# Slot-class split, on-chip transposes in the triangular solve, and start-up and priority rework in a two-layer four-branch trunk kernel

A Trainium2 kernel in Tile, reviewed for correctness before it was run.

## The reference

~~~python
import math
import jax, jax.numpy as jnp
from jax import lax
import numpy as np
D_MODEL = 2048
BATCH = 1
SEQ = 256
DEPTH = 2
CHUNK = 64
NORM_EPS = 1e-6
ROPE_THETA = 500000.0
N_BRANCH = 4
BRANCH_W = D_MODEL // 2
GLA_HEADS = 4
GLA_DK = BRANCH_W // 2 // GLA_HEADS
GLA_DV = BRANCH_W // GLA_HEADS
GLA_RANK = 16
GLA_TAU = 16.0
DSA_HEADS = 8
DSA_HD = BRANCH_W // DSA_HEADS
DSA_ROT = DSA_HD // 4
IDX_HEADS = 8
IDX_HD = 64
IDX_ROT = IDX_HD // 4
TOPK_MAX = 256
DSA_QBLOCK = 64
RWKV_HD = 64
RWKV_HEADS = BRANCH_W // RWKV_HD
RWKV_DECAY_RANK = 96
RWKV_A_RANK = 96
RWKV_DECAY_SCALE = 0.606531
RWKV_GN_EPS = 64e-5
RWKV_KK_EPS = 1e-12
SGU_CHUNK = 128
SGU_GROUPS = 8
SGU_GW = BRANCH_W // SGU_GROUPS
SGU_LN_EPS = 1e-5
A_COLS = (GLA_HEADS * GLA_DK, GLA_HEADS * GLA_DK, BRANCH_W, GLA_RANK, BRANCH_W)
B_COLS = (BRANCH_W, BRANCH_W, BRANCH_W, IDX_HEADS * IDX_HD, IDX_HD, IDX_HEADS, BRANCH_W)
C_COLS = (BRANCH_W, BRANCH_W, BRANCH_W, RWKV_DECAY_RANK, RWKV_A_RANK, BRANCH_W)
D_COLS = (2 * BRANCH_W, BRANCH_W)
GROUP_COLS = (sum(A_COLS), sum(B_COLS), sum(C_COLS), sum(D_COLS), N_BRANCH * D_MODEL)
N_IN_COLS = sum(GROUP_COLS)
kernel_name = "hybrid_gla_dsa_rwkv7_sgu_gated_merge"
F32 = jnp.float32
def _split(t, sizes):
    return jnp.split(t, np.cumsum(sizes)[:-1].tolist(), axis=-1)
def _rmsnorm(x, g):
    x32 = x.astype(F32)
    y = x32 * lax.rsqrt(jnp.mean(x32 * x32, axis=-1, keepdims=True) + NORM_EPS)
    return (y * g.astype(F32)).astype(x.dtype)
def _layernorm(x, g, b, eps):
    x32 = x.astype(F32)
    mu = jnp.mean(x32, axis=-1, keepdims=True)
    xc = x32 - mu
    var = jnp.mean(xc * xc, axis=-1, keepdims=True)
    return xc * lax.rsqrt(var + eps) * g.astype(F32) + b.astype(F32)
def _rope_tables(positions, rot_dim):
    inv = ROPE_THETA ** (-jnp.arange(0, rot_dim, 2, dtype=F32) / rot_dim)
    ang = positions.astype(F32)[..., None] * inv
    return jnp.cos(ang), jnp.sin(ang)
def _partial_rope(t, cos, sin):
    half = cos.shape[-1]
    t32 = t.astype(F32)
    x1, x2, rest = t32[..., :half], t32[..., half:2 * half], t32[..., 2 * half:]
    c, s = cos[:, :, None, :], sin[:, :, None, :]
    return jnp.concatenate([x1 * c - x2 * s, x2 * c + x1 * s, rest], axis=-1).astype(t.dtype)
def _token_shift(t):
    return jnp.pad(t[:, :-1], ((0, 0), (1, 0), (0, 0)))
def _gla_branch(q, k, v, g_lr, gate, w_g2, b_g, head_g):
    bsz, seq, _ = q.shape
    nc = seq // CHUNK
    log_a = jax.nn.log_sigmoid((g_lr @ w_g2 + b_g).astype(F32)) / GLA_TAU
    def chunks(t, hd):
        return t.astype(F32).reshape(bsz, nc, CHUNK, GLA_HEADS, hd).swapaxes(0, 1)
    qc = chunks(q, GLA_DK) * GLA_DK ** -0.5
    kc, lc = chunks(k, GLA_DK), chunks(log_a, GLA_DK)
    vc = chunks(v, GLA_DV)
    def step(state, inp):
        q_c, k_c, v_c, l_c = inp
        cum = jnp.cumsum(l_c, axis=1)
        total = cum[:, -1]
        k_dec = k_c * jnp.exp(total[:, None] - cum)
        state = state * jnp.exp(total)[..., None] + jnp.einsum('bchk,bchv->bhkv', k_dec, v_c)
        out = jnp.einsum('bchk,bhkv->bchv', q_c, state)
        return state, out
    state0 = jnp.zeros((bsz, GLA_HEADS, GLA_DK, GLA_DV), F32)
    _, o = lax.scan(step, state0, (qc, kc, vc, lc))
    o = o.swapaxes(0, 1).reshape(bsz, seq, GLA_HEADS, GLA_DV)
    o = _rmsnorm(o, head_g)
    return o.reshape(bsz, seq, BRANCH_W) * jax.nn.silu(gate.astype(F32))
def _dsa_branch(q, k, v, iq, ik, iw, gate, cos_a, sin_a, cos_i, sin_i):
    bsz, seq, _ = q.shape
    topk = min(TOPK_MAX, seq // 4)
    q = _partial_rope(q.reshape(bsz, seq, DSA_HEADS, DSA_HD), cos_a, sin_a)
    k = _partial_rope(k.reshape(bsz, seq, DSA_HEADS, DSA_HD), cos_a, sin_a)
    v = v.reshape(bsz, seq, DSA_HEADS, DSA_HD)
    iq = _partial_rope(iq.reshape(bsz, seq, IDX_HEADS, IDX_HD), cos_i, sin_i)
    ik = _partial_rope(ik[:, :, None, :], cos_i, sin_i)[:, :, 0]
    iw = iw.astype(F32) * (IDX_HEADS * IDX_HD) ** -0.5
    nqb = seq // DSA_QBLOCK
    key_chunk = jnp.arange(seq) // CHUNK
    def blocks(t):
        return t.reshape(bsz, nqb, DSA_QBLOCK, *t.shape[2:]).swapaxes(0, 1)
    def attend(args):
        qb, iqb, iwb, q0 = args
        rel = jax.nn.relu(jnp.einsum('bqhd,bsd->bqhs', iqb, ik).astype(F32))
        score = jnp.einsum('bqh,bqhs->bqs', iwb, rel)
        q_chunk = (q0 + jnp.arange(DSA_QBLOCK)) // CHUNK
        admissible = key_chunk[None, :] <= q_chunk[:, None]
        score = jnp.where(admissible[None], score, -jnp.inf)
        top_val, top_idx = lax.top_k(score, topk)
        valid = jnp.isfinite(top_val)
        k_sel = jax.vmap(lambda t, i: t[i])(k, top_idx)
        v_sel = jax.vmap(lambda t, i: t[i])(v, top_idx)
        logits = jnp.einsum('bqhd,bqkhd->bqhk', qb, k_sel).astype(F32) * DSA_HD ** -0.5
        logits = jnp.where(valid[:, :, None, :], logits, -jnp.inf)
        probs = jax.nn.softmax(logits, axis=-1)
        return jnp.einsum('bqhk,bqkhd->bqhd', probs, v_sel.astype(F32))
    starts = jnp.arange(nqb, dtype=jnp.int32) * DSA_QBLOCK
    o = lax.map(attend, (blocks(q), blocks(iq), blocks(iw), starts))
    o = o.swapaxes(0, 1).reshape(bsz, seq, BRANCH_W)
    return o * jax.nn.silu(gate.astype(F32))
def _rwkv7_branch(c, mu, w0, w_w2, a0, w_a2, k_k, k_a, r_k, lnx_g, lnx_b):
    bsz, seq, _ = c.shape
    c = c.astype(F32)
    c = c + (_token_shift(c) - c) * mu.astype(F32)
    r, k, v, w_lr, a_lr, gate = _split(c, C_COLS)
    w_log = -RWKV_DECAY_SCALE * jax.nn.sigmoid(w0 + jnp.tanh(w_lr) @ w_w2.astype(F32))
    a = jax.nn.sigmoid(a0 + a_lr @ w_a2.astype(F32))
    kk = k * k_k
    k = k * (1.0 + (a - 1.0) * k_a)
    def heads(t):
        return t.reshape(bsz, seq, RWKV_HEADS, RWKV_HD)
    r, k, v, w_log, a, kk = (heads(t) for t in (r, k, v, w_log, a, kk))
    kk = kk * lax.rsqrt(jnp.sum(kk * kk, axis=-1, keepdims=True) + RWKV_KK_EPS)
    def step(state, inp):
        r_t, w_t, k_t, v_t, kk_t, a_t = inp
        sa = jnp.einsum('bhvk,bhk->bhv', state, -kk_t)
        state = (state * w_t[:, :, None, :]
                 + sa[..., None] * (kk_t * a_t)[:, :, None, :]
                 + v_t[..., None] * k_t[:, :, None, :])
        return state, jnp.einsum('bhvk,bhk->bhv', state, r_t)
    xs = tuple(jnp.moveaxis(t, 1, 0) for t in (r, jnp.exp(w_log), k, v, kk, a))
    state0 = jnp.zeros((bsz, RWKV_HEADS, RWKV_HD, RWKV_HD), F32)
    _, y = lax.scan(step, state0, xs)
    y = jnp.moveaxis(y, 0, 1)
    y = _layernorm(y, lnx_g.reshape(RWKV_HEADS, RWKV_HD), lnx_b.reshape(RWKV_HEADS, RWKV_HD), RWKV_GN_EPS)
    y = y + jnp.sum(r * k * r_k.astype(F32), axis=-1, keepdims=True) * v
    return y.reshape(bsz, seq, BRANCH_W) * jax.nn.silu(gate)
def _sgu_branch(z, gate, ln_g, ln_b, w_s, b_s):
    bsz, seq, _ = z.shape
    z = jax.nn.gelu(z.astype(F32), approximate=False)
    u, v = jnp.split(z, 2, axis=-1)
    v = _layernorm(v, ln_g, ln_b, SGU_LN_EPS)
    nch = seq // SGU_CHUNK
    v = v.reshape(bsz, nch, SGU_CHUNK, SGU_GROUPS, SGU_GW)
    pos_chunk = jnp.arange(SGU_CHUNK) // CHUNK
    mask = pos_chunk[None, :] <= pos_chunk[:, None]
    ws = jnp.where(mask[None], w_s.astype(F32), 0.0)
    sv = jnp.einsum('gij,bcjgd->bcigd', ws, v) + b_s.astype(F32).T[None, None, :, :, None]
    return u * sv.reshape(bsz, seq, BRANCH_W) * jax.nn.silu(gate.astype(F32))
def setup_inputs(seed: int = 0) -> dict:
    key = jax.random.key(seed)
    ks = jax.random.split(key, 32)
    L, W = DEPTH, BRANCH_W
    def nrm(k, shape, scale):
        return jax.random.normal(k, shape, F32) * scale
    def gain(k, shape):
        return 1.0 + nrm(k, shape, 0.1)
    positions = (jax.random.randint(ks[1], (BATCH, 1), 0, 4096) * CHUNK
                 + jnp.arange(SEQ)[None, :]).astype(jnp.int32)
    return {
        "x": nrm(ks[0], (BATCH, SEQ, D_MODEL), 1.0),
        "positions": positions,
        "norm_pre": gain(ks[2], (L, D_MODEL)),
        "norm_post": gain(ks[3], (L, D_MODEL)),
        "w_in": nrm(ks[4], (L, D_MODEL, N_IN_COLS), D_MODEL ** -0.5),
        "gla_w_g2": nrm(ks[5], (L, GLA_RANK, GLA_HEADS * GLA_DK), GLA_RANK ** -0.5),
        "gla_b_g": 0.5 + nrm(ks[6], (L, GLA_HEADS * GLA_DK), 0.1),
        "gla_head_g": gain(ks[7], (L, GLA_DV)),
        "rwkv_mu": jax.random.uniform(ks[8], (L, sum(C_COLS)), F32),
        "rwkv_w0": nrm(ks[9], (L, W), 1.0),
        "rwkv_w_w2": nrm(ks[10], (L, RWKV_DECAY_RANK, W), 0.5 * RWKV_DECAY_RANK ** -0.5),
        "rwkv_a0": nrm(ks[11], (L, W), 0.5),
        "rwkv_w_a2": nrm(ks[12], (L, RWKV_A_RANK, W), 0.5 * RWKV_A_RANK ** -0.5),
        "rwkv_k_k": 0.85 + nrm(ks[13], (L, W), 0.05),
        "rwkv_k_a": gain(ks[14], (L, W)),
        "rwkv_r_k": nrm(ks[15], (L, RWKV_HEADS, RWKV_HD), 0.1),
        "rwkv_lnx_g": gain(ks[16], (L, W)),
        "rwkv_lnx_b": nrm(ks[17], (L, W), 0.02),
        "sgu_ln_g": gain(ks[18], (L, W)),
        "sgu_ln_b": nrm(ks[19], (L, W), 0.02),
        "sgu_w_s": nrm(ks[20], (L, SGU_GROUPS, SGU_CHUNK, SGU_CHUNK), SGU_CHUNK ** -0.5),
        "sgu_b_s": gain(ks[21], (L, SGU_GROUPS, SGU_CHUNK)),
        "w_proj": nrm(ks[22], (L, N_BRANCH, W, D_MODEL), W ** -0.5),
        "w_out": nrm(ks[23], (L, D_MODEL, D_MODEL), D_MODEL ** -0.5),
    }
def reference(x, positions, norm_pre, norm_post, w_in, gla_w_g2, gla_b_g, gla_head_g,
              rwkv_mu, rwkv_w0, rwkv_w_w2, rwkv_a0, rwkv_w_a2, rwkv_k_k, rwkv_k_a, rwkv_r_k,
              rwkv_lnx_g, rwkv_lnx_b, sgu_ln_g, sgu_ln_b, sgu_w_s, sgu_b_s, w_proj, w_out):
    bsz, seq, _ = x.shape
    cos_a, sin_a = _rope_tables(positions, DSA_ROT)
    cos_i, sin_i = _rope_tables(positions, IDX_ROT)
    for l in range(DEPTH):
        h = _rmsnorm(x, norm_pre[l])
        p = h @ w_in[l]
        pa, pb, pc, pd, pm = _split(p, GROUP_COLS)
        ya = _gla_branch(*_split(pa, A_COLS), gla_w_g2[l], gla_b_g[l], gla_head_g[l])
        yb = _dsa_branch(*_split(pb, B_COLS), cos_a, sin_a, cos_i, sin_i)
        yc = _rwkv7_branch(pc, rwkv_mu[l], rwkv_w0[l], rwkv_w_w2[l], rwkv_a0[l], rwkv_w_a2[l],
                           rwkv_k_k[l], rwkv_k_a[l], rwkv_r_k[l], rwkv_lnx_g[l], rwkv_lnx_b[l])
        yd = _sgu_branch(*_split(pd, D_COLS), sgu_ln_g[l], sgu_ln_b[l], sgu_w_s[l], sgu_b_s[l])
        ys = jnp.stack([ya, yb, yc, yd], axis=2).astype(x.dtype)
        proj = jnp.einsum('bsgw,gwd->bsgd', ys, w_proj[l])
        gates = jax.nn.sigmoid(pm.reshape(bsz, seq, N_BRANCH, D_MODEL).astype(F32))
        merged = jnp.einsum('bsgd,bsgd->bsd', gates, proj.astype(F32)).astype(x.dtype)
        x = x + _rmsnorm(merged @ w_out[l], norm_post[l])
    return x
_drawn_inputs = setup_inputs
def setup_inputs(seed=0):
    import zlib
    import numpy as np
    out = dict(_drawn_inputs(seed))
    spreads = {}
    factors = {'rwkv_k_k': 5.764, 'rwkv_lnx_b': 4.299, 'sgu_ln_b': 6.08}
    for name, (base, spread) in spreads.items():
        noise = np.random.default_rng([zlib.crc32(name.encode()), seed]).standard_normal(out[name].shape)
        drawn = base * np.exp(spread * noise) if base else spread * noise
        out[name] = __import__('jax').numpy.asarray(drawn.astype(out[name].dtype))
    for name, factor in factors.items():
        out[name] = (out[name] * factor).astype(out[name].dtype)
    return out
~~~

## The kernel before

This version passed the check below.

Parts that the change does not touch are left out, as marked.

~~~python
from contextlib import ExitStack
import numpy as np
import concourse.bass as bass
import concourse.tile as tile
from concourse import mybir
F32 = mybir.dt.float32
F32R = mybir.dt.float32r
I32 = mybir.dt.int32
AF = mybir.ActivationFunctionType
OP = mybir.AluOpType
AX = mybir.AxisListType
PSUM = bass.MemoryType.PSUM
DRAM = bass.MemoryType.DRAM
DM, SEQ, DEPTH, W = 2048, 256, 2, 1024
KT = DM // 128
EPS = 1e-6
DECAY = 0.606531
NEG, HIT, THR, BIG = -3.0e38, -3.4e38, -3.2e38, -1.0e30
TWO_PI = (6.28125, 0.0019350051879882812, 3.019916050561733e-07)
RAW_BUFS, SPLIT_BUFS = 3, 3
A0, B0, C0, D0, M0 = 0, 3088, 7768, 12056, 15128
def r_(a, n):
# ... lines 23 to 54 left out
def pack_stream(w_in, w_proj, w_out, depth=DEPTH):
    parts = []
    for l in range(depth):
        for kind, g, cols in blocks():
            src = {"in": w_in[l], "out": w_out[l], "proj": None if g is None else w_proj[l, g]}[kind]
            s = np.concatenate([src[:, a:b] for a, b in cols], axis=1) if len(cols) > 1 else src[:, cols[0][0]:cols[0][1]]
            k, n = s.shape[0] // 128, s.shape[1]
            rk = per_dma(n)
            parts.append(s.reshape(k // rk, rk, 128, n).transpose(0, 2, 1, 3).reshape(-1))
    return np.concatenate(parts)
NPCOL = 106
def pack_small(i, depth=DEPTH):
    f = lambda n: np.asarray(i[n])
    cols = []
    for l in range(depth):
# ... lines 70 to 73 left out
        big = np.concatenate([mu[:3072], mu[3264:]]).reshape(4, 8, 128).transpose(2, 1, 0).reshape(128, 32)
        cols.append(np.concatenate([
            cm(f("norm_pre")[l]), big, pad, cm(f("rwkv_k_k")[l]), cm(f("rwkv_k_a")[l]), cm(f("rwkv_r_k")[l].reshape(-1)),
            cm(f("rwkv_lnx_g")[l]), cm(f("rwkv_lnx_b")[l]), f("sgu_b_s")[l].T, np.zeros((128, 8), np.float32)], axis=1))
    pcol = np.stack(cols)
    w2 = np.stack([np.concatenate([f("rwkv_w_w2"), f("rwkv_w0")[:, None]], axis=1),
                   np.concatenate([f("rwkv_w_a2"), f("rwkv_a0")[:, None]], axis=1)], axis=2)[:depth]
    wg2 = np.concatenate([f("gla_w_g2"), f("gla_b_g")[:, None]], axis=1)[:depth]
    wst = f("sgu_w_s").transpose(0, 3, 1, 2)[:depth]
    rows = np.concatenate([f("gla_head_g"), f("sgu_ln_g"), f("sgu_ln_b"), f("norm_post"),
                           f("sgu_b_s").reshape(-1, 1024)], axis=1)[:depth]
    c = np.arange(128)
# ... lines 86 to 92 left out
        np.broadcast_to(inv, (128, 16))], axis=1).astype(np.float32)
    con = np.ascontiguousarray
    return {"pcol": con(pcol), "w2": con(w2), "wg2": con(wg2), "wst": con(wst), "rows": con(rows), "cst": con(cst)}
NCST = 128 * 4 + 2 + 16
class Trunk:
    def __init__(self, ctx, tc, ins, out, depth=DEPTH, dbg=None):
        self.ctx, self.tc, self.nc, self.i, self.out, self.depth = ctx, tc, tc.nc, ins, out, depth
        self.dbg = dbg
        self.sb = ctx.enter_context(tc.tile_pool(name="sb", bufs=1))
        self.ps = ctx.enter_context(tc.tile_pool(name="ps", bufs=4, space=PSUM))
        self.dr = ctx.enter_context(tc.tile_pool(name="dr", bufs=1, space=DRAM))
        self.off = 0
        self.BUFS = {"s8": 2, "c8": 6, "tt": 1, "ev": 2, "t2": 8, "s1": 5, "xT": 16, "Y": 2, "c1": 2, "bs": 2, "SP": 2, "zz": 3}
    def t(self, cls, shape, name, dt=F32, bufs=None):
        return self.sb.tile(shape, dt, name=name, tag=cls, bufs=bufs or self.BUFS[cls])
    def one(self, shape, name, dt=F32, bufs=1):
        return self.sb.tile(shape, dt, name=name, tag=name, bufs=bufs)
    def pm(self, shape, name="mx", tag="mx"):
        return self.ps.tile(shape, F32, name=name, tag=tag, bufs=2)
    def pc(self, shape, name):
        return self.pm(shape, name, "mc")
    def act(self, out, in_, f=AF.Copy, **kw):
        self.nc.scalar.activation(out, in_, f, **kw)
    def tt(self, out, a, b, op, eng=None):
        (eng or self.nc.vector).tensor_tensor(out, a, b, op)
    def ts(self, out, a, s1, op0, s2=None, op1=None):
        if s2 is None:
            self.nc.vector.tensor_scalar(out, a, s1, None, op0=op0)
        else:
            self.nc.vector.tensor_scalar(out, a, s1, s2, op0=op0, op1=op1)
    def stt(self, out, a, s, b, op0, op1, **kw):
        self.nc.vector.scalar_tensor_tensor(out, a, s, b, op0=op0, op1=op1, **kw)
    def mm(self, out, lhsT, rhs, start=True, stop=True, **kw):
        self.nc.tensor.matmul(out, lhsT, rhs, start=start, stop=stop, **kw)
    def tr(self, out, in_):
        n = in_.shape[0]
        self.nc.tensor.transpose(out, in_, self.ident[:n, :n])
    def dump(self, name, ap):
        if self.dbg is not None and name in self.dbg:
            self.nc.gpsimd.dma_start(self.dbg[name], ap)
    def rsqrt(self, out, in_, scale, eps):
        n = in_.shape[1]
        self.ts(out, in_, scale, OP.mult, eps, OP.add)
        self.nc.gpsimd.tensor_tensor(out, out, self.mhalf[:, :n], OP.pow)
    def weights(self, nk, width, apart=(), shift=0):
        n = 2048 // (2 * width)
# ... lines 139 to 142 left out
        for q in range(nk // rk):
            raw = self.one([128, rk, width], "raw", bufs=RAW_BUFS)
            nc.sync.dma_start(raw, bass.AP(tensor=ws.tensor, offset=ws.offset + self.off,
                                           ap=[[rk * width, 128], [width, rk], [1, width]]))
            self.off += 128 * rk * width
            for b in range(rk):
                if q * rk + b in apart:
                    if m % n == 0:
                        own = self.t("c8", [128, n, 2, width], "wown", F32R)
                    wh, wl = own[:, m % n, 0, :], own[:, m % n, 1, :]
                    m += 1
# ... lines 154 to 159 left out
    def product(self, xT, nk, width, apart=(), alone=()):
        pa = [self.ps.tile([128, width], F32, name=f"mm{t}", tag="mm", bufs=4) for t in range(2)]
# ... lines 162 to 188 left out
    def product_cm(self, xT, nk, width, shift=16):
        pa = [self.ps.tile([128, 2, 256], F32, name=f"mc{t}", tag="mm", bufs=4) for t in range(width // 256)]
# ... lines 191 to 193 left out
    def product_both(self, xT, nk):
        pa, pb = (self.ps.tile([128, 2, 256], F32, name=f"mb{t}", tag="mm", bufs=4) for t in range(2))
# ... lines 196 to 198 left out
        return pa, pb
    def split_T(self, dst, ps, scale=None):
        if scale is None:
            self.act(dst[:, 0, :], ps)
            self.tt(dst[:, 1, :], ps, dst[:, 0, :].bitcast(F32), OP.subtract)
        else:
            self.act(dst[:, 0, :], ps, scale=scale)
            self.stt(dst[:, 1, :], ps, scale, dst[:, 0, :].bitcast(F32), OP.mult, OP.subtract)
    def to_T(self, tiles, y, n, scale=None):
        for j0 in range(0, n, 2):
            m = min(2, n - j0)
# ... lines 210 to 231 left out
    def consts(self):
# ... lines 233 to 240 left out
        self.mhalf = self.one([128, 16], "mhalf")
        nc.gpsimd.memset(self.mhalf, -0.5)
        self.inner = self.one([128, 256], "inner")
        nc.gpsimd.memset(self.inner, 1.0)
        nc.gpsimd.memset(self.inner[:, 0:256:64], 0.0)
    def rope_tables(self):
        nc = self.nc
        inv = self.inv
        pi = self.t("c1", [128, 2], "posi", I32)
        nc.scalar.dma_start(pi, self.i["positions"].rearrange("b (t p) -> p (b t)", p=128))
        pf = self.t("c1", [128, 2], "posf")
        nc.vector.tensor_copy(pf, pi)
        ang, n1, n2, tmp = (self.t("s1", [128, 2, 16], n) for n in ("ang", "n1", "n2", "rtmp"))
        for t in range(2):
            self.ts(ang[:, t, :], inv, pf[:, t:t + 1], OP.mult)
# ... lines 256 to 260 left out
        rnd(n1, ang, i2 / 4096.0)
        self.stt(tmp, n1, -4096.0 * 2.0 * np.pi, ang, OP.mult, OP.add)
        rnd(n2, tmp, i2)
        for c in TWO_PI:
            self.stt(ang, n1, -4096.0 * c, ang, OP.mult, OP.add)
            self.stt(ang, n2, -c, ang, OP.mult, OP.add)
        rnd(n2, ang, i2)
        for c in TWO_PI:
            self.stt(ang, n2, -c, ang, OP.mult, OP.add)
        lim = 3.1415925
        self.ts(ang, ang, lim, OP.min, -lim, OP.max)
        self.sin, self.cos = (self.one([128, 2, 16], n) for n in ("sin", "cos"))
        self.act(self.sin, ang, AF.Sin)
        self.ts(tmp, ang, -1.0, OP.mult)
        self.tt(tmp, tmp, ang, OP.max)
        self.ts(tmp, tmp, -1.0, OP.mult, float(np.float32(np.pi / 2)), OP.add)
        self.act(self.cos, tmp, AF.Sin)
        self.dump("cos", self.cos)
        self.dump("sin", self.sin)
    def load_x(self, src):
        X = []
        for t in range(2):
            x = self.t("s8", [128, DM], f"x{t}")
            for c in range(2):
                (self.nc.sync if c else self.nc.scalar).dma_start(x[:, c * 1024:(c + 1) * 1024], src[t, :, c * 1024:(c + 1) * 1024])
            X.append(x)
        return X
    def norm(self, x, h):
        ss = self.one([128, 4], "ss", bufs=2)
        for c in range(4):
            junk = self.t("t2", [128, 512], "junk")
            self.act(junk, x[:, c * 512:(c + 1) * 512], AF.Square, accum_out=ss[:, c:c + 1])
        s1 = self.one([128, 1], "ss1", bufs=2)
        self.nc.vector.tensor_reduce(s1, ss, AX.X, OP.add)
        self.rsqrt(s1, s1, 1.0 / DM, EPS)
        for c in range(4):
            if c % 2:
                self.act(h[:, c], x[:, c * 512:(c + 1) * 512], scale=s1)
            else:
                self.ts(h[:, c], x[:, c * 512:(c + 1) * 512], s1, OP.mult)
    def pre(self, H):
        xT = [self.t("xT", [128, 2, 256], "xT", F32R) for _ in range(KT)]
        for t in range(2):
            for j in range(0, KT, 4):
                ps = self.pm([128, 4, 128], "trT")
                for b in range(4):
                    self.tr(ps[:, b, :], H[t][:, j // 4, b * 128:(b + 1) * 128])
                for b in range(4):
                    s = self.pcol[:, j + b:j + b + 1]
                    hi, lo = (xT[j + b][:, a, t * 128:(t + 1) * 128] for a in range(2))
                    self.act(hi, ps[:, b, :], scale=s)
                    self.stt(lo, ps[:, b, :], s, hi.bitcast(F32), OP.mult, OP.subtract)
        return xT
    def layer(self, l, H, src):
        nc, i = self.nc, self.i
        self.pcol = self.one([128, NPCOL], "pcol", bufs=2)
        nc.scalar.dma_start(self.pcol, i["pcol"][l])
        self.l = l
        self.xT = self.pre(H)
        if l == 0:
            self.rope_tables()
        self.small()
        self.c_begin()
        for p in range(8):
            self.c_pair(p)
        self.c_solve()
        ys = {g: [] for g in range(4)}
        self.c_chain(ys[2])
        self.b_index()
        for p in range(4):
            self.b_pair(p, ys[1])
        self.m2 = [self.t("c8", [128, DM], "m2") for _ in range(2)]
        self.mT = []
        self.merge(2, ys, True)
        self.a_decay()
        for j in range(2):
            ga = self.gate(512)
            for h in (2 * j, 2 * j + 1):
                self.a_head(h, ga[:, :, (h % 2) * 256:(h % 2) * 256 + 256], ys[0])
        self.merge(1, ys)
        self.d_mixer(ys[3])
        self.merge(0, ys)
        self.merge(3, ys, last=True)
        return self.finish(src, last=l == self.depth - 1)
    def gate(self, n):
        pa = self.product(self.xT, KT, n)
        g = self.t("ev", [128, 2, n], "gate")
        for t in range(2):
            self.gate_of(g[:, t, :], pa[t])
        return g
    def gate_of(self, out, ps):
        self.act(out, ps, AF.Tanh, scale=0.5)
        self.stt(out, out, 1.0, ps, OP.add, OP.mult)
    def small(self):
        nc, l = self.nc, self.l
        pa = self.product(self.xT, KT, 280, range(9), range(9))
        s = self.t("ev", [128, 2, 280], "small")
        for t in range(2):
            self.act(s[:, t, :], pa[t])
        self.w2 = self.t("s8", [97, 2, 1024], "w2")
        for a, b in ((0, 96), (96, 97)):
            nc.scalar.dma_start(self.w2[a:b], self.i["w2"][l, a:b])
        ps = self.pm([128, 2, 256], "trS")
        for j in range(2):
            for t in range(2):
                self.tr(ps[0:96, j, t * 128:(t + 1) * 128], s[:, t, j * 96:(j + 1) * 96])
        c = self.t("t2", [96, 2, 257], "lrc")
        nc.gpsimd.memset(c[:, :, 0:1], 0.0)
        self.act(c[:, :, 1:257], ps[0:96])
        d = self.t("t2", [96, 2, 256], "lrd")
        self.tt(d, c[:, :, 0:256], c[:, :, 1:257], OP.subtract)
        wT, aT = self.one([97, 256], "wT"), self.one([97, 256], "aT")
        nc.gpsimd.memset(wT, 1.0)
        nc.gpsimd.memset(aT, 1.0)
        self.stt(wT[0:96], d[:, 0, :], self.pcol[0:96, 48:49], c[:, 0, 1:257], OP.mult, OP.add)
        self.act(wT[0:96], wT[0:96], AF.Tanh)
        self.stt(aT[0:96], d[:, 1, :], self.pcol[0:96, 49:50], c[:, 1, 1:257], OP.mult, OP.add)
        self.wT, self.aT = wT, aT
        pg = self.pm([128, 256], "pg")
        for t in range(2):
            self.tr(pg[0:16, t * 128:(t + 1) * 128], s[:, t, 192:208])
        self.gT = self.one([17, 256], "gT")
        nc.gpsimd.memset(self.gT, 1.0)
        self.act(self.gT[0:16], pg[0:16])
        ik = s[:, :, 208:272].rearrange("p t (h d) -> p t h d", h=1)
        self.rope(ik, 8, 1, 2)
        ikd = self.t("s1", [128, 2, 2, 64], "ikd")
        nc.vector.tensor_copy(ikd, s[:, :, 208:272].unsqueeze(2).to_broadcast([128, 2, 2, 64]))
        pk = self.pm([128, 256], "pk")
        for t in range(2):
            self.tr(pk[:, t * 128:(t + 1) * 128], ikd[:, t].rearrange("p a d -> p (a d)"))
        self.ikT = self.one([128, 2, 256], "ikT")
        nc.gpsimd.memset(self.ikT, 0.0)
        for a in range(2):
            self.act(self.ikT[a * 64:a * 64 + 64, a, :], pk[a * 64:a * 64 + 64])
        self.iw = self.one([128, 2, 8], "iw")
        self.ts(self.iw, s[:, :, 272:280], 512.0 ** -0.5, OP.mult)
    def zero_padded(self, name):
        z = self.t("zz", [128, 2, 4, 2, 64], name)
        self.nc.gpsimd.memset(z, 0.0)
        return z
    def c_pair(self, p):
        nc, pc = self.nc, self.pcol
        pa = self.product_cm(self.xT, KT, 512)
        c = self.t("ev", [128, 4, 257], "cc")
# ... lines 406 to 419 left out
        P = self.one([128, 4, 65], "P", bufs=2)
        nc.gpsimd.memset(P[:, :, 0:1], 1.0)
        self.act(P[:, :, 1:65], sg.rearrange("p (c t) -> p c t", c=4), AF.Exp, scale=-DECAY)
        nc.gpsimd.tensor_copy(self.pend[:, p, :], P[:, :, 64])
        pinv = self.t("s1", [128, 256], "pinv")
        nc.vector.reciprocal(pinv.rearrange("p (c t) -> p c t", c=4), P[:, :, 1:65])
        pA = self.pm([128, 256], "pA")
        self.mm(pA, self.w2[:, 1, p * 128:(p + 1) * 128], self.aT)
        a = self.t("s1", [128, 256], "ca")
        self.act(a, pA, AF.Tanh, scale=0.5)
        self.ts(a, a, 0.5, OP.mult, 0.5, OP.add)
        k2 = self.t("s1", [128, 256], "k2")
        self.ts(k2, a, -1.0, OP.add, pc[:, 58 + p:59 + p], OP.mult)
        self.stt(k2, k2, 1.0, k, OP.add, OP.mult)
        sq = self.t("s1", [128, 256], "sq")
        self.act(sq, k, AF.Square, scale=pc[:, 50 + p:51 + p])
        pn = self.pc([128, 4], "pn")
        for t in range(2):
            self.mm(pn[:, 2 * t:2 * t + 2], sq[:, t * 128:(t + 1) * 128], self.ind)
        nf = self.one([128, 4], "nf", bufs=2)
        self.rsqrt(nf, pn, 1.0, 1e-12)
        nb = self.t("s1", [128, 2, 2, 64], "nb")
        nc.gpsimd.tensor_copy(nb, nf.rearrange("p (t h) -> p t h", t=2).unsqueeze(3).to_broadcast([128, 2, 2, 64]))
        pb = self.pm([128, 256], "pb")
        for t in range(2):
            self.tr(pb[:, t * 128:(t + 1) * 128], nb[:, t].rearrange("p h d -> p (h d)"))
        kk = self.t("s1", [128, 256], "kk")
        self.stt(kk, k, pc[:, 50 + p:51 + p], pb, OP.mult, OP.mult)
        bs = self.t("bs", [128, 2, 256], "bs")
        zr = self.t("s1", [128, 256], "zr")
        self.stt(zr, r, pc[:, 66 + p:67 + p], k2, OP.mult, OP.mult)
        pz = self.pc([128, 256], "pzr")
        self.mm(pz, self.blk, zr)
        self.tt(bs[:, 0, :], pz, v, OP.mult)
        self.act(bs[:, 1, :], g, AF.Tanh, scale=0.5)
        self.stt(bs[:, 1, :], bs[:, 1, :], 1.0, g, OP.add, OP.mult)
        self.bsd.append(self.dr.tile([128, 2, 256], F32, name="bsd", bufs=8))
        nc.gpsimd.dma_start(self.bsd[p], bs)
        ch = lambda z: z.rearrange("p (c t) -> p c t", c=4)
        ar = self.AR[p // 4][:, p % 4]
        self.stt(ar[:, :, 0, :], ch(kk), -1.0, P[:, :, 0:64], OP.mult, OP.mult)
        self.tt(ar[:, :, 1, :], ch(r), P[:, :, 1:65], OP.mult)
        kb = self.t("t2", [128, 4, 128], "kb")
        slot = lambda o, s: bass.AP(tensor=kb.tensor, offset=kb.offset + o, ap=[kb.ap[0], [256, 2], [s, 2], [1, 64]])
        e4 = lambda z: z.rearrange("p (a b t) -> p a b t", a=2, b=2)
        self.tt(kk, kk, a, OP.mult)
        self.tt(slot(0, 192), e4(k2), e4(pinv), OP.mult)
        self.tt(slot(64, 64), e4(kk), e4(pinv), OP.mult)
        G = self.t("Y", [128, 2, 4, 128], "G")
        pg = [self.pc([128, 4, 2, 64], "pG") for _ in range(2)]
        for s in range(4):
            q = 2 * (s % 2) + s // 2
            for h in range(2):
                H = slice(h * 64, h * 64 + 64)
                self.mm(pg[h][:, s].rearrange("p a t -> p (a t)"), kb[H, q, :], ar[H, q].rearrange("p a t -> p (a t)"))
        for h in range(2):
            self.tt(G[:, :, :, h * 64:h * 64 + 64].rearrange("p a s t -> p s a t"), pg[h],
                    self.maskg.unsqueeze(1).to_broadcast([128, 4, 2, 64]), OP.mult)
        for j in range(2):
            nc.gpsimd.dma_start(self.Gd[:, :, p, j, :], G[:, j])
        ks = self.t("t2", [128, 4, 128], "ks")
        nc.gpsimd.tensor_tensor(ks, kb, P[:, :, 64:65].to_broadcast([128, 4, 128]), OP.mult)
        pk = self.pc([128, 4, 128], "pkt")
        for q in range(4):
            self.tr(pk[:, q, :], ks[:, q, :])
        self.act(self.KT[p // 4][:, p % 4], pk)
        pv = self.pm([128, 2, 128], "pv")
        for t in range(2):
            self.tr(pv[:, t, :], v[:, t * 128:(t + 1) * 128])
        vu = self.VU[p // 4][:, p % 4]
        self.act(vu[0:64, 0:4:2, :], pv[0:64])
        self.act(vu[64:128, 1:4:2, :], pv[64:128])
    def c_begin(self):
        self.AR, self.KT, self.VU, self.bsd = [], [], [], []
        for g in range(2):
            self.AR.append(self.t("c8", [128, 4, 4, 2, 64], "AR"))
            self.KT.append(self.t("c8", [128, 4, 4, 128], "KT"))
            vu = self.t("c8", [128, 4, 4, 128], "VU")
            self.nc.gpsimd.memset(vu[64:128, :, 0:4:2, :], 0.0)
            self.nc.gpsimd.memset(vu[0:64, :, 1:4:2, :], 0.0)
            self.VU.append(vu)
        self.Gd = self.dr.tile([128, 4, 8, 2, 128], F32, name="Gd", bufs=2)
        self.pend = self.one([128, 8, 4], "pend")
    def c_solve(self):
        nc = self.nc
        Gd = self.Gd.rearrange("r q p a t -> r (q p) a t")
        XM = self.t("s8", [128, 2, 32, 32], "slv")
        X, M = XM[:, 0], XM[:, 1]
        for h in range(2):
            for b in range(2):
                for qp in range(2):
                    g, r, c = (2 * h + b) * 32 + qp * 16, (64 if qp == 0 else 0) + b * 32, h * 64 + b * 32
                    nc.scalar.dma_start(M[g:g + 16], Gd[r:r + 32, qp * 16:qp * 16 + 16, 0, c:c + 32].rearrange("j q t -> q j t"))
        nc.gpsimd.memset(X, 0.0)
        nc.gpsimd.memset(X.rearrange("p i t -> p (i t)")[:, 0:1024:33], 1.0)
        tmp = self.t("Y", [128, 32, 32], "slvt")
        for j in range(31):
            o = tmp[:, 0:j + 1, 0:31 - j]
            self.tt(o, X[:, 0:j + 1, j:j + 1].to_broadcast([128, j + 1, 31 - j]),
                    M[:, j:j + 1, j + 1:32].to_broadcast([128, j + 1, 31 - j]), OP.mult)
            self.tt(X[:, 0:j + 1, j + 1:32], X[:, 0:j + 1, j + 1:32], o, OP.add)
        d2 = self.dr.tile([2, 2, 32, 32, 32], F32, name="d2", bufs=2)
        nc.scalar.dma_start(d2.rearrange("a b q j t -> (a b q) j t"), X)
        TT = self.t("tt", [128, 32, 64], "TT")
        for h in range(2):
            nc.gpsimd.memset(TT[h * 64 + 32:h * 64 + 64, :, 0:32], 0.0)
            for qp in range(2):
                r = 64 if qp == 0 else 0
                nc.scalar.dma_start(TT[h * 64:h * 64 + 32, qp * 16:qp * 16 + 16, 32:64],
                                    Gd[r:r + 32, qp * 16:qp * 16 + 16, 0, h * 64 + 32:h * 64 + 64])
            for b in range(2):
                g = h * 64 + b * 32
                nc.scalar.dma_start(TT[g:g + 32, :, b * 32:(b + 1) * 32], d2[h, b].rearrange("q j t -> j q t"))
        TA, Z = X, M
        for h in range(2):
            nc.vector.transpose(TA[h * 64:h * 64 + 32], TT[h * 64:h * 64 + 32, :, 0:32])
        lo, hi = ([slice(h * 64 + o, h * 64 + o + 32) for h in range(2)] for o in (0, 32))
        for b in range(2):
            pz = self.pc([128, 16, 32], "pzt")
            for q in range(16):
                for h in range(2):
                    self.mm(pz[hi[h], q, :], TT[lo[h], b * 16 + q, 32:64], TA[lo[h], b * 16 + q, :])
            for h in range(2):
                self.act(Z[hi[h], b * 16:(b + 1) * 16, :], pz[hi[h]])
        for b in range(2):
            pe = self.pc([128, 16, 32], "pet")
            for q in range(16):
                for h in range(2):
                    self.mm(pe[lo[h], q, :], Z[hi[h], b * 16 + q, :], TT[hi[h], b * 16 + q, 32:64])
            for h in range(2):
                self.act(TT[lo[h], b * 16:(b + 1) * 16, 32:64], pe[lo[h]])
        self.TT = TT
        self.dump("TT", TT)
    def c_chain(self, ys):
        nc = self.nc
        H = [slice(0, 64), slice(64, 128)]
        pend = lambda g, q, s: self.pend[s, 4 * g:4 * g + 4, q:q + 1].to_broadcast([64, 4, 64])
        Ys = [self.t("Y", [128, 2, 4, 128], "Y") for _ in range(2)]
        SP = [None, None]
        wbd, sb = self.zero_padded("wbd"), [self.zero_padded("sbd") for _ in range(2)]
        for q in range(4):
            t, par = q // 2, q % 2
            U, O = H[1 - par], H[par]
            qi = par * 2 + t
            G = self.t("s8", [128, 8, 2, 128], "Gq")
# ... lines 565 to 567 left out
            def times_S(ps, g, a):
                for p, h in both:
                    self.mm(ps[H[h], p, :], self.AR[g][:, p, q, a, :], sbd[:, g][:, p, h, :], p == 0, False, skip_group_check=True)
            pws = [self.pc([128, 4, 64], "pW") for _ in range(2)]
            for g in range(2):
                if q:
                    times_S(pws[g], g, 0)
                for p, h in both:
                    self.mm(pws[g][H[h], p, :], G[:, 4 * g + p, 0, H[h]], self.VU[g][:, p, q, H[h]],
                            q == 0 and p == 0, True, skip_group_check=True)
                nc.vector.tensor_copy(wbd[:, g][H[0], :, 0, :], pws[g][H[0]])
                self.act(wbd[:, g][H[1], :, 1, :], pws[g][H[1]])
            for g in range(2):
# ... lines 581 to 679 left out
    def b_pair(self, p, ys):
# ... lines 681 to 686 left out
        T = []
# ... lines 688 to 762 left out
    def a_head(self, h, g, ys):
# ... lines 764 to 768 left out
        H = [slice(0, 64), slice(64, 128)]
# ... lines 770 to 780 left out
        S = None
        for t in range(2):
# ... lines 783 to 786 left out
            for par in range(2):
                q = 2 * t + par
                Sn = self.t("s1", [128, 256], "aS")
                if S is None:
                    nc.vector.tensor_copy(Sn, pk[par])
                else:
                    self.stt(Sn, S, self.atot[:, h, q:q + 1], pk[par], OP.mult, OP.add)
                S = Sn
                Sq.append(Sn)
            po = self.pm([128, 256], "pao")
            for par in range(2):
                self.mm(po, qz[:, t, par], Sq[par], par == 0, par == 1)
            self.act(y[:, t, :], po, AF.Square, accum_out=ss[:, t:t + 1])
            self.rsqrt(ss[:, t:t + 1], ss[:, t:t + 1], 1.0 / 256, EPS)
            self.stt(y[:, t, :], po, ss[:, t:t + 1], self.hg, OP.mult, OP.mult)
            self.stt(y[:, t, :], y[:, t, :], 0.5, g[:, t, :], OP.mult, OP.mult)
        self.y_slots(ys, 2 * h)
        self.to_T(ys[2 * h:2 * h + 2], lambda t, j: y[:, t, j * 128:(j + 1) * 128], 2)
    def d_mixer(self, ys):
        nc, l = self.nc, self.l
        ws = self.t("Y", [128, 8, 128], "wsT")
        nc.scalar.dma_start(ws, self.i["wst"][l])
        nc.gpsimd.memset(ws[64:128, :, 0:64], 0.0)
        ln = self.t("s8", [128, 2, 1024], "lngb")
        for j in range(2):
            nc.scalar.dma_start(ln[:, j, :], self.i["rows"][l, 256 + 1024 * j:1280 + 1024 * j].partition_broadcast(128))
        bs = self.t("ev", [128, 8, 128], "dbs")
        nc.scalar.dma_start(bs, self.i["rows"][l, 4352:5376].partition_broadcast(128).rearrange("p (g i) -> p g i", g=8))
        v = self.t("s8", [128, 2, 1024], "dv")
        for b in range(2):
            pa = self.product(self.xT, KT, 512)
            for t in range(2):
                self.act(v[:, t, b * 512:(b + 1) * 512], pa[t], AF.Gelu)
        for t in range(2):
            st = self.one([128, 2, 6], "dst", bufs=2)
            mv = self.one([128, 2], "dmv", bufs=2)
            rs = self.one([128, 1], "drs", bufs=2)
            for b in range(2):
                nc.vector.bn_stats(st[:, b, :], v[:, t, b * 512:(b + 1) * 512])
            nc.vector.bn_aggr(mv, st.rearrange("p b s -> p (b s)"))
            self.rsqrt(rs, mv[:, 1:2], 1.0, 1e-5)
            self.ts(v[:, t, :], v[:, t, :], mv[:, 0:1], OP.subtract, rs, OP.mult)
            self.tt(v[:, t, :], v[:, t, :], ln[:, 0, :], OP.mult)
            self.tt(v[:, t, :], v[:, t, :], ln[:, 1, :], OP.add)
        for b in range(2):
            pa = self.product_cm(self.xT, KT, 512, 56)
            u = self.t("ev", [128, 4, 256], "du")
            for j in range(2):
                self.act(u[:, 2 * j:2 * j + 2, :], pa[j], AF.Gelu)
            for j in range(2):
                ps = self.pm([128, 2, 2, 128], "psv")
                g0 = 4 * b + 2 * j
                for g in range(2):
                    for t in range(2):
                        self.mm(ps[:, g, t, :], v[:, t, (g0 + g) * 128:(g0 + g + 1) * 128], ws[:, g0 + g, :])
                o = u[:, 2 * j:2 * j + 2, :]
                w = self.t("t2", [128, 2, 2, 128], "dsv")
                self.tt(w, ps, bs[:, g0:g0 + 2, :].unsqueeze(2).to_broadcast([128, 2, 2, 128]), OP.add)
                self.tt(o, o, w.rearrange("p g t i -> p g (t i)"), OP.mult)
            pa = self.product_cm(self.xT, KT, 512, 56)
            self.y_slots(ys, 4 * b)
            for j in range(2):
                g = self.t("t2", [128, 2, 256], "dg")
                self.gate_of(g, pa[j])
                o = u[:, 2 * j:2 * j + 2, :]
                self.stt(o, o, 0.5, g, OP.mult, OP.mult)
                self.split_2(self.yT[:, 2 * j:2 * j + 2], o)
    def merge(self, g, ys, first=False, last=False):
        nc = self.nc
        if self.dbg is not None and f"y{g}" in self.dbg:
            for k in range(8):
                nc.gpsimd.dma_start(self.dbg[f"y{g}"][:, k], ys[g][k].bitcast(F32))
        for d in range(4):
            pa = self.product(self.xT, KT, 512)
            th = []
            for t in range(2):
                z = self.t("t2", [128, 512], "th")
                self.act(z, pa[t], AF.Tanh, scale=0.5)
                th.append(z)
            pa = self.product(ys[g], 8, 512)
            for t in range(2):
                m = self.m2[t][:, d * 512:(d + 1) * 512]
                if first:
                    self.stt(m, th[t], 1.0, pa[t], OP.add, OP.mult)
                else:
                    self.stt(th[t], th[t], 1.0, pa[t], OP.add, OP.mult)
                    self.tt(m, m, th[t], OP.add)
            if last:
                z = [self.t("xT", [128, 2, 256], "xT", F32R) for _ in range(4)]
                self.to_T(z, lambda t, j: self.m2[t][:, (4 * d + j) * 128:(4 * d + j + 1) * 128], 4, 0.5)
                self.mT += z
    def finish(self, src, last):
        nc, l = self.nc, self.l
        X = self.load_x(src)
        npost = self.t("tt", [128, DM], "npost")
        nc.scalar.dma_start(npost, self.i["rows"][l, 2304:4352].partition_broadcast(128))
        ss, s1 = [self.one([128, 4], f"osum{t}") for t in range(2)], []
        o = [self.t("c8", [128, 4, 512], "o") for _ in range(2)]
        for d in range(4):
            pa = self.product(self.mT, KT, 512, *((range(8, KT), range(5, KT)) if d == 3 else ()))
            for t in range(2):
                junk = self.t("t2", [128, 512], "junk")
                self.act(junk, pa[t], AF.Square, accum_out=ss[t][:, d:d + 1])
                self.tt(o[t][:, d], pa[t], npost[:, d * 512:(d + 1) * 512], OP.mult)
                if d == 3:
                    s1.append(self.one([128, 1], "orsq", bufs=2))
                    with self.tc.high_priority():
                        nc.vector.tensor_reduce(s1[t], ss[t], AX.X, OP.add)
                        self.rsqrt(s1[t], s1[t], 1.0 / DM, EPS)
        dst = self.out if last else self.dr.tile([2, 128, DM], F32, name="xs")
        for t in range(2):
            for d in range(4):
                s = slice(d * 512, (d + 1) * 512)
                self.stt(X[t][:, s], o[t][:, d], s1[t], X[t][:, s], OP.mult, OP.add)
                (nc.gpsimd if not last else nc.sync if d % 2 else nc.scalar).dma_start(dst[t, :, s], X[t][:, s])
            if not last:
                with self.tc.high_priority():
                    self.norm(X[t], o[t])
        return o, dst
    def run(self):
        src = self.i["x"]
        X = self.load_x(src)
        H = [x.rearrange("p (d c) -> p d c", d=4) for x in X]
        self.consts()
        for t in range(2):
            self.norm(X[t], H[t])
        for l in range(self.depth):
            H, src = self.layer(l, H, src)
def shapes(depth=DEPTH):
    n = sum((1024 if k == "proj" else 2048) * sum(b - a for a, b in c) for k, _, c in blocks()) * depth
    return {"x": (2, 128, DM), "positions": (1, SEQ), "w": (n,), "pcol": (depth, 128, NPCOL), "w2": (depth, 97, 2, 1024),
            "wg2": (depth, 17, 512), "wst": (depth, 128, 8, 128), "rows": (depth, 5376), "cst": (128, NCST)}
def kernel(**inputs):
    import concourse.bacc as bacc
    from concourse.bass_utils import run_bass_kernel_spmd
    f = {k: np.asarray(v) for k, v in inputs.items()}
    given = pack_small(f)
    given["w"] = pack_stream(f["w_in"], f["w_proj"], f["w_out"])
    given["x"] = np.ascontiguousarray(f["x"].reshape(2, 128, DM))
    given["positions"] = np.ascontiguousarray(f["positions"])
    nc = bacc.Bacc("TRN2", target_bir_lowering=False, num_devices=1, dynamic_dma_scratch_size=8192)
    arrays, ins = {}, {}
    for n, s in shapes().items():
# ... lines 930 to 932 left out
        ins[n] = nc.dram_tensor(f"in_{n}_dram", s, mybir.dt.from_np(a.dtype), kind="ExternalInput").ap()
    out = nc.dram_tensor("out_0_dram", (2, 128, DM), F32, kind="ExternalOutput").ap()
    with tile.TileContext(nc, schedule_with_timeline_sim=True) as tc, ExitStack() as ctx:
        Trunk(ctx, tc, ins, out).run()
    r = run_bass_kernel_spmd(nc, [arrays], core_ids=[0])
    return r.results[0]["out_0_dram"].reshape(1, SEQ, DM)
~~~

## The change

The change shortens serial stretches of the kernel. In `c_solve` the solved 32×32 blocks no longer go through DRAM: two VectorE block transposes with permuted views place them in `TT` and `TA` directly. The first norm is shared between ScalarE and VectorE by computing one half with `bn_stats`, the transposes in `pre` get high priority, and the rope tables move behind the first product. The 8 KiB class is split into `c8` (4) and `vu` (2), and `npost` moves to the `Y` class, so that the accumulators stop competing for slots with weight prefetch and branch outputs.

~~~diff
--- before.py
+++ after.py
@@ -101,9 +101,9 @@
         self.sb = ctx.enter_context(tc.tile_pool(name="sb", bufs=1))
         self.ps = ctx.enter_context(tc.tile_pool(name="ps", bufs=4, space=PSUM))
         self.dr = ctx.enter_context(tc.tile_pool(name="dr", bufs=1, space=DRAM))
         self.off = 0
-        self.BUFS = {"s8": 2, "c8": 6, "tt": 1, "ev": 2, "t2": 8, "s1": 5, "xT": 16, "Y": 2, "c1": 2, "bs": 2, "SP": 2, "zz": 3}
+        self.BUFS = {"s8": 2, "c8": 4, "vu": 2, "tt": 1, "ev": 2, "t2": 8, "s1": 5, "xT": 16, "Y": 2, "c1": 2, "bs": 2, "SP": 2, "zz": 3}
     def t(self, cls, shape, name, dt=F32, bufs=None):
         return self.sb.tile(shape, dt, name=name, tag=cls, bufs=bufs or self.BUFS[cls])
     def one(self, shape, name, dt=F32, bufs=1):
         return self.sb.tile(shape, dt, name=name, tag=name, bufs=bufs)
@@ -284,16 +284,24 @@
             for c in range(2):
                 (self.nc.sync if c else self.nc.scalar).dma_start(x[:, c * 1024:(c + 1) * 1024], src[t, :, c * 1024:(c + 1) * 1024])
             X.append(x)
         return X
-    def norm(self, x, h):
-        ss = self.one([128, 4], "ss", bufs=2)
-        for c in range(4):
-            junk = self.t("t2", [128, 512], "junk")
-            self.act(junk, x[:, c * 512:(c + 1) * 512], AF.Square, accum_out=ss[:, c:c + 1])
+    def norm(self, x, h, stats=False):
         s1 = self.one([128, 1], "ss1", bufs=2)
-        self.nc.vector.tensor_reduce(s1, ss, AX.X, OP.add)
-        self.rsqrt(s1, s1, 1.0 / DM, EPS)
+        if stats:
+            st, mv = self.t("c1", [128, 4, 6], "nst"), self.t("s1", [128, 2], "nmv")
+            for c in range(4):
+                self.nc.vector.bn_stats(st[:, c, :], x[:, c * 512:(c + 1) * 512])
+            self.nc.vector.bn_aggr(mv, st.rearrange("p b s -> p (b s)"))
+            self.stt(s1, mv[:, 0:1], mv[:, 0:1], mv[:, 1:2], OP.mult, OP.add)
+            self.rsqrt(s1, s1, 1.0, EPS)
+        else:
+            ss = self.one([128, 4], "ss", bufs=2)
+            for c in range(4):
+                junk = self.t("t2", [128, 512], "junk")
+                self.act(junk, x[:, c * 512:(c + 1) * 512], AF.Square, accum_out=ss[:, c:c + 1])
+            self.nc.vector.tensor_reduce(s1, ss, AX.X, OP.add)
+            self.rsqrt(s1, s1, 1.0 / DM, EPS)
         for c in range(4):
             if c % 2:
                 self.act(h[:, c], x[:, c * 512:(c + 1) * 512], scale=s1)
             else:
@@ -302,24 +310,23 @@
         xT = [self.t("xT", [128, 2, 256], "xT", F32R) for _ in range(KT)]
         for t in range(2):
             for j in range(0, KT, 4):
                 ps = self.pm([128, 4, 128], "trT")
-                for b in range(4):
-                    self.tr(ps[:, b, :], H[t][:, j // 4, b * 128:(b + 1) * 128])
-                for b in range(4):
-                    s = self.pcol[:, j + b:j + b + 1]
-                    hi, lo = (xT[j + b][:, a, t * 128:(t + 1) * 128] for a in range(2))
-                    self.act(hi, ps[:, b, :], scale=s)
-                    self.stt(lo, ps[:, b, :], s, hi.bitcast(F32), OP.mult, OP.subtract)
+                with self.tc.high_priority():
+                    for b in range(4):
+                        self.tr(ps[:, b, :], H[t][:, j // 4, b * 128:(b + 1) * 128])
+                    for b in range(4):
+                        s = self.pcol[:, j + b:j + b + 1]
+                        hi, lo = (xT[j + b][:, a, t * 128:(t + 1) * 128] for a in range(2))
+                        self.act(hi, ps[:, b, :], scale=s)
+                        self.stt(lo, ps[:, b, :], s, hi.bitcast(F32), OP.mult, OP.subtract)
         return xT
     def layer(self, l, H, src):
         nc, i = self.nc, self.i
         self.pcol = self.one([128, NPCOL], "pcol", bufs=2)
         nc.scalar.dma_start(self.pcol, i["pcol"][l])
         self.l = l
         self.xT = self.pre(H)
-        if l == 0:
-            self.rope_tables()
         self.small()
         self.c_begin()
         for p in range(8):
             self.c_pair(p)
@@ -328,9 +335,9 @@
         self.c_chain(ys[2])
         self.b_index()
         for p in range(4):
             self.b_pair(p, ys[1])
-        self.m2 = [self.t("c8", [128, DM], "m2") for _ in range(2)]
+        self.m2 = [self.t("vu", [128, DM], "m2") for _ in range(2)]
         self.mT = []
         self.merge(2, ys, True)
         self.a_decay()
         for j in range(2):
@@ -353,8 +360,10 @@
         self.stt(out, out, 1.0, ps, OP.add, OP.mult)
     def small(self):
         nc, l = self.nc, self.l
         pa = self.product(self.xT, KT, 280, range(9), range(9))
+        if l == 0:
+            self.rope_tables()
         s = self.t("ev", [128, 2, 280], "small")
         for t in range(2):
             self.act(s[:, t, :], pa[t])
         self.w2 = self.t("s8", [97, 2, 1024], "w2")
@@ -465,9 +474,9 @@
         self.tt(kk, kk, a, OP.mult)
         self.tt(slot(0, 192), e4(k2), e4(pinv), OP.mult)
         self.tt(slot(64, 64), e4(kk), e4(pinv), OP.mult)
         G = self.t("Y", [128, 2, 4, 128], "G")
-        pg = [self.pc([128, 4, 2, 64], "pG") for _ in range(2)]
+        pg = [f([128, 4, 2, 64], "pG") for f in (self.pc, self.pm)]
         for s in range(4):
             q = 2 * (s % 2) + s // 2
             for h in range(2):
                 H = slice(h * 64, h * 64 + 64)
@@ -493,9 +502,9 @@
         self.AR, self.KT, self.VU, self.bsd = [], [], [], []
         for g in range(2):
             self.AR.append(self.t("c8", [128, 4, 4, 2, 64], "AR"))
             self.KT.append(self.t("c8", [128, 4, 4, 128], "KT"))
-            vu = self.t("c8", [128, 4, 4, 128], "VU")
+            vu = self.t("vu", [128, 4, 4, 128], "VU")
             self.nc.gpsimd.memset(vu[64:128, :, 0:4:2, :], 0.0)
             self.nc.gpsimd.memset(vu[0:64, :, 1:4:2, :], 0.0)
             self.VU.append(vu)
         self.Gd = self.dr.tile([128, 4, 8, 2, 128], F32, name="Gd", bufs=2)
@@ -517,23 +526,19 @@
             o = tmp[:, 0:j + 1, 0:31 - j]
             self.tt(o, X[:, 0:j + 1, j:j + 1].to_broadcast([128, j + 1, 31 - j]),
                     M[:, j:j + 1, j + 1:32].to_broadcast([128, j + 1, 31 - j]), OP.mult)
             self.tt(X[:, 0:j + 1, j + 1:32], X[:, 0:j + 1, j + 1:32], o, OP.add)
-        d2 = self.dr.tile([2, 2, 32, 32, 32], F32, name="d2", bufs=2)
-        nc.scalar.dma_start(d2.rearrange("a b q j t -> (a b q) j t"), X)
-        TT = self.t("tt", [128, 32, 64], "TT")
+        TT, TA, Z = self.t("tt", [128, 32, 64], "TT"), tmp, M
+        nc.vector.transpose(TA.rearrange("p q j -> p j q"), X)
+        nc.vector.transpose(TT[:, :, 0:32].rearrange("p q t -> p t q"), X.rearrange("p j t -> p t j"))
         for h in range(2):
-            nc.gpsimd.memset(TT[h * 64 + 32:h * 64 + 64, :, 0:32], 0.0)
+            s = slice(h * 64 + 32, h * 64 + 64)
+            self.act(TT[s, :, 32:64], TT[s, :, 0:32])
+            nc.gpsimd.memset(TT[s, :, 0:32], 0.0)
             for qp in range(2):
                 r = 64 if qp == 0 else 0
                 nc.scalar.dma_start(TT[h * 64:h * 64 + 32, qp * 16:qp * 16 + 16, 32:64],
                                     Gd[r:r + 32, qp * 16:qp * 16 + 16, 0, h * 64 + 32:h * 64 + 64])
-            for b in range(2):
-                g = h * 64 + b * 32
-                nc.scalar.dma_start(TT[g:g + 32, :, b * 32:(b + 1) * 32], d2[h, b].rearrange("q j t -> j q t"))
-        TA, Z = X, M
-        for h in range(2):
-            nc.vector.transpose(TA[h * 64:h * 64 + 32], TT[h * 64:h * 64 + 32, :, 0:32])
         lo, hi = ([slice(h * 64 + o, h * 64 + o + 32) for h in range(2)] for o in (0, 32))
         for b in range(2):
             pz = self.pc([128, 16, 32], "pzt")
             for q in range(16):
@@ -828,9 +833,9 @@
             self.ts(v[:, t, :], v[:, t, :], mv[:, 0:1], OP.subtract, rs, OP.mult)
             self.tt(v[:, t, :], v[:, t, :], ln[:, 0, :], OP.mult)
             self.tt(v[:, t, :], v[:, t, :], ln[:, 1, :], OP.add)
         for b in range(2):
-            pa = self.product_cm(self.xT, KT, 512, 56)
+            pa = self.product_cm(self.xT, KT, 512)
             u = self.t("ev", [128, 4, 256], "du")
             for j in range(2):
                 self.act(u[:, 2 * j:2 * j + 2, :], pa[j], AF.Gelu)
             for j in range(2):
@@ -842,9 +847,9 @@
                 o = u[:, 2 * j:2 * j + 2, :]
                 w = self.t("t2", [128, 2, 2, 128], "dsv")
                 self.tt(w, ps, bs[:, g0:g0 + 2, :].unsqueeze(2).to_broadcast([128, 2, 2, 128]), OP.add)
                 self.tt(o, o, w.rearrange("p g t i -> p g (t i)"), OP.mult)
-            pa = self.product_cm(self.xT, KT, 512, 56)
+            pa = self.product_cm(self.xT, KT, 512)
             self.y_slots(ys, 4 * b)
             for j in range(2):
                 g = self.t("t2", [128, 2, 256], "dg")
                 self.gate_of(g, pa[j])
@@ -877,18 +882,20 @@
                 self.mT += z
     def finish(self, src, last):
         nc, l = self.nc, self.l
         X = self.load_x(src)
-        npost = self.t("tt", [128, DM], "npost")
-        nc.scalar.dma_start(npost, self.i["rows"][l, 2304:4352].partition_broadcast(128))
+        npost = []
+        for j in range(2):
+            npost.append(self.t("Y", [128, 1024], "npost"))
+            nc.scalar.dma_start(npost[j], self.i["rows"][l, 2304 + 1024 * j:3328 + 1024 * j].partition_broadcast(128))
         ss, s1 = [self.one([128, 4], f"osum{t}") for t in range(2)], []
-        o = [self.t("c8", [128, 4, 512], "o") for _ in range(2)]
+        o = [self.t("vu", [128, 4, 512], "o") for _ in range(2)]
         for d in range(4):
             pa = self.product(self.mT, KT, 512, *((range(8, KT), range(5, KT)) if d == 3 else ()))
             for t in range(2):
                 junk = self.t("t2", [128, 512], "junk")
                 self.act(junk, pa[t], AF.Square, accum_out=ss[t][:, d:d + 1])
-                self.tt(o[t][:, d], pa[t], npost[:, d * 512:(d + 1) * 512], OP.mult)
+                self.tt(o[t][:, d], pa[t], npost[d // 2][:, (d % 2) * 512:(d % 2) * 512 + 512], OP.mult)
                 if d == 3:
                     s1.append(self.one([128, 1], "orsq", bufs=2))
                     with self.tc.high_priority():
                         nc.vector.tensor_reduce(s1[t], ss[t], AX.X, OP.add)
@@ -905,12 +912,16 @@
         return o, dst
     def run(self):
         src = self.i["x"]
         X = self.load_x(src)
+        warm = self.t("s1", [128, 1], "warm")
+        self.nc.gpsimd.memset(warm, 0.0)
+        self.act(warm, warm, AF.Square)
         H = [x.rearrange("p (d c) -> p d c", d=4) for x in X]
         self.consts()
         for t in range(2):
-            self.norm(X[t], H[t])
+            with self.tc.high_priority():
+                self.norm(X[t], H[t], t == 1)
         for l in range(self.depth):
             H, src = self.layer(l, H, src)
 def shapes(depth=DEPTH):
     n = sum((1024 if k == "proj" else 2048) * sum(b - a for a, b in c) for k, _, c in blocks()) * depth
~~~

## The check

The check is the build for the chip, then a run in the instruction-level simulator with its race detector on. The run must end, and the outputs must be finite and agree with the reference within bounds. The ways it can end:

A. it passes
B. a data race: two accesses to the same memory (SBUF, PSUM or DRAM) that nothing orders, a PSUM bank conflict among them
C. a semaphore race: a wait that different increments can meet, or an increment or clear that is not ordered with a wait and can change what the wait sees
D. deadlock or hang: instructions wait on each other for ever, whether the build finds the cycle, the simulator stops, or the run times out
E. NaN or inf turns up in an output or on the way
F. wrong values: finite, but they differ from the reference by more than the check allows
G. a read of memory that was never written or still holds another tile's data, or an access out of bounds
H. the build refuses the kernel: no space, an operand or instruction that the hardware rules do not allow, or a check of the builder such as low-precision accumulation
I. the chip stops the program with an error

## The review, before the run

**Transposes in `c_solve` (most intricate).** Let g be the first partition of a 32-partition block.
- The old path gave `TT[g+j, q, b*32+t] = X[g+q, j, t]` and `TA[h*64+t, q, j] = X[h*64+q, j, t]`.
- The Trainium skill's VectorE page says the engine transposes 32×32 blocks independently, so each block keeps its place.
- `nc.vector.transpose(TA.rearrange("p q j -> p j q"), X)` takes, for each j, the block (q, t). It writes `TA[g+t, q, j] = X[g+q, j, t]`, which matches.
- The second call reads X as (t, j) and writes `TT[g+j, q, t] = X[g+q, j, t]` in columns 0:32. That is final for b=0.
- For b=1, `self.act(TT[s, :, 32:64], TT[s, :, 0:32])` moves the block right, and only then does the memset clear 0:32. Tile sees the read-then-write pair and orders it.
- The lower halves' columns 32:64 still come from `Gd`. All four quadrants of `TT` are written, and the DMA bytes are disjoint from the transpose bytes.
- The old call already used fp32, three-dimensional views and a strided input. What is new is 128 partitions, a permuted output and, in the second call, a permuted input.

**Lifetimes in `c_solve`.** `TA` is now `tmp`, so a `Y` slot is held until the `pzt` matmuls finish. `Ys` needs both `Y` slots, but nothing before the release of `tmp` depends on `Ys`. `Z = M` is overwritten only after the solve loop's last read. Dropping `d2` removes a DRAM dependency and adds none.

**Slots: `c8` 6→4, `vu` 2.** Total bytes are unchanged.
- `vu`: `VU`, then `m2`, then `o`, two each. `VU` ends in `c_chain`, before the first `m2` write in `merge(2)`. `m2` ends at the last `to_T`, which `mT` needs before `finish` can write `o`. `o` is read as H in `pre`, before the next `VU` memset.
- `c8`, visible users: `AR` 2 and `KT` 2, which is 4.
- `small` has 9 apart tiles at n = 2048//560 = 3, giving 3 `wown`.
- `finish` at d=3 has 8 apart tiles at n = 2, giving 4 `wown`. With `o` moved away, that fits exactly.
- `y_slots` is not shown. If the branch outputs are 8 KiB tiles in `c8`, two per branch, at most two branches are live between merges, which is 4.

The doubtful place is the hidden part of `b_index`, `b_pair` and `a_decay`. Previously two spare `c8` slots existed between the chain and `m2`. A hidden long-lived `c8` tile there would now block. The old peak after `merge(2)` (`m2` 2 plus 4 outputs) maps cleanly onto 4+2.

**`Y` for `npost`.** Two 4 KiB tiles fit. `wsT` is released in `d_mixer`, and the next `G` waits only for the multiplies. The slices 2304+1024j to 3328+1024j and the index `npost[d // 2]` cover all 2048 columns.

**PSUM.** `pG` now takes one `mc` and one `mx` bank. The two row groups still write different banks. Tags total 4+2+2 = 8 banks. `pb` is evacuated by `kk` before, and `pv` follows in `mx`, so there is no cycle.

**Norm.** E[x²] = mean² + var, and the `stt` computes that. `rsqrt` then gets scale 1.0 and the same EPS. Each chunk is 512 wide, as in `d_mixer`. `mhalf` is set in `consts()` before the norm. The rounding change is at fp32 level, which leaves a slight risk of a top-k flip.

**SBUF.** `nst` needs 96 B in `c1`. The space is tight, and the largest hidden `c1` tile is not visible. Growth would be about 128 B per partition at worst.

**Other points found safe.**
- `warm` is memset before it is read.
- `rope_tables` still precedes `self.rope`, and its `s1`/`c1` use is unchanged.
- `high_priority` changes ready order but not data dependencies, and each tag keeps its first-write order.
- `shift` 16 is the value `c_pair` already uses at the same shape.

**Least trust:** the `c8` count over the hidden branch code, then the permuted 128-partition transpose.

A 80%, B 2%, C 1%, D 6%, E 1%, F 4%, G 2%, H 4%, I 0%

Forecast: A

## The result

The version passed the check. It also gave the right result on a Trainium2 chip.

## Which parts matter

Each of these was run through the same check:

- the change without its part at lines 521 to 535 (from `d2 = self.dr.tile([2, 2, 32, 32, 32], F32, name="d2", bufs=2)`) of the kernel before: passed the check
- the change without its part at lines 832 to 884 (from `pa = self.product_cm(self.xT, KT, 512, 56)`) of the kernel before: was refused by the build ("IndexError: too many indices for AP: access pattern is 1-dimensional, but 2 were indexed /   line 945, in kernel: Trunk(ctx, tc, ins, out).run() /   line 923, in run: H, src = self.layer(l, H, src)")

## Why

The version passed. For each risky place, the following lines carry it.

**Solve transposes.** Let g be the first partition of a 32-partition block.
- `nc.vector.transpose(TA.rearrange("p q j -> p j q"), X)` handles one (q, t) block per j, so `TA[g+t, q, j] = X[g+q, j, t]`. The old route through `d2` and `TT` gave the same value on the partitions that `TA[lo[h], ...]` reads. The other half of `TA` is written but never read.
- The second call reads X as (t, j), so `TT[g+j, q, t] = X[g+q, j, t]` in columns 0:32.
- The b=1 blocks belong in columns 32:64. `self.act(TT[s, :, 32:64], TT[s, :, 0:32])` moves them, and the memset of 0:32 follows. With the memset still first, as in the old order, the copy would have moved zeros (not run).
- `TA` became `tmp` because X feeds both transposes. With `TA` still X, the first call would have overwritten the second call's input (not run).
- The `Gd` DMAs fill columns 32:64 of the lower halves, which no transpose writes.

The change without this part also passed. The rest of the change therefore does not depend on it, and the DRAM route still works beside the new slots.

**`vu`, two slots.** The code order is `pre` reading H, the `VU` memsets, `c_chain`, the first `m2` write in `merge(2)`, the last `to_T`, then the `o` writes. Each tile's last printed reader comes earlier in code than the next holder's first write. In `finish`, every product reads all of `mT`, so all the `to_T` reads of `m2` precede `o`. Each wait points backwards and no cycle forms.

**`c8`, four slots.** `AR` and `KT` take 2+2. `small` has 9 apart tiles at n = 2048 // 560 = 3, which makes 3 `wown`. `finish` at d=3 has 8 apart tiles at n = 2, which makes 4. With `o` still in `c8` beside those 4, six slots would be wanted. The branch-output slots lie in omitted lines. For them the passing build is the evidence, because a slot deadlock is found there.

**`npost`.** Two 1024-wide tiles fit the 4 KiB `Y` size and cover entries 2304 to 4352 of `rows` for the layer. The tiles and the index `npost[d // 2][:, ...]` belong together. The build that left out lines 832 to 884 stopped with "too many indices for AP: access pattern is 1-dimensional, but 2 were indexed". The likely reading is that the old single tile met the new index: `npost[d // 2]` then picks one partition row, which cannot take two indices. The innermost frame is not printed. That refusal says nothing against the old `shift` of 56 or the old `tt` slot, and nothing about `o` in `c8`, which that version also restored.

**PSUM.** `pG` takes one bank from `mc` and one from `mx`, so the two h halves, on different row groups, still write different banks. By the Trainium skill's PSUM page, two row tiles of one tiling mode writing one bank and quadrant at the same time collide. Each half fills a whole 2 KiB bank, so the two could not have shared one. `pb` is read by `kk` earlier in code than `pG`, and `pv` comes after it.

**Norm.** `self.stt(s1, mv[:, 0:1], mv[:, 0:1], mv[:, 1:2], OP.mult, OP.add)` forms mean² + variance, which is the mean square. The following scale is therefore 1.0. Keeping `1.0 / DM` would have divided twice (not run). `mhalf` is set in `consts()`, which runs before the norm.

**Order.** `rope_tables` still precedes `self.rope` in `small`. `high_priority` moves ready work and leaves data dependencies alone.

**Not settled.** The runs do not isolate the norm, the `pG` move, the priorities, the slot split or the shift. No timing is shown, so any gain is open.

## On a chip

The version also gave the right result on a Trainium2 chip, so the permuted fp32 transposes and the split `pG` banks hold there for the input that was run. A simulator pass by itself does not settle hardware behaviour, though the check's race detector does cover PSUM bank conflicts, which the Trainium skill's PSUM page says can return wrong data. Nothing shown measures speed or repeated runs.

## The review in hindsight

The forecast was right. The deciding steps were the index work on both transposes ("which matches"; "That is final for b=0") and the observation that the copy to columns 32:64 precedes the memset. The slot count by lifetime did the rest: three users of `vu` in sequence, and 3 or 4 `wown` against four `c8` slots.

The review named the `c8` count over omitted branch code as the place of least trust and kept 6% for D. That was fair, since the lines that would settle it were not printed. Its pairing of `npost[d // 2]` with the two-tile list is the pairing that the refused partial version appears to have lost. No real flaw shows.

## What to carry to other kernels

When a trip through DRAM is replaced by on-chip block transposes, write the index equation for old and new per 32-partition block. Then check that a source used twice is not also a destination, and that a copy out of a region comes before the clear of it. When one slot class is split in two, list each tile's first write and last read in code order and count what is live at each peak. When one tile becomes a list of tiles, change the allocation and every index together: a version with part of such a change left out was refused by the build.
